# A change to a kernel

A Trainium2 kernel in raw Bass. Each change is traced through the code before it is run; then its result is given, and at the end why.

## The inputs

From the reference program:

~~~python
D_MODEL = 2048
BATCH = 1
SEQ = 256
DEPTH = 1
N_MIXERS = 2
N_META = 16
CONV_WIDTH = 31
HEAD_DIM = 64
N_HEADS = D_MODEL // HEAD_DIM
N_KV_HEADS = N_HEADS // 8
GROUP = N_HEADS // N_KV_HEADS
WINDOW = 128
BLOCK = 128
N_BUCKETS = 32
MAX_DISTANCE = 128
D_FF = ((8 * D_MODEL + 3 * 256 - 1) // (3 * 256)) * 256
QKV_WIDTH = (N_HEADS + 2 * N_KV_HEADS) * HEAD_DIM
RMS_EPS = 1e-6
LN_EPS = 1e-5
NEG_INF = -1e30
CHUNK = 64
CONV_WIDTH_2 = 1024
CONV_K = 3
SGU_WIDTH = 1024
SGU_HEADS = 8
SGU_HEAD_DIM = SGU_WIDTH // SGU_HEADS
SGU_BLOCK = 128
N_BRANCH = 2
IN_COLS = 3 * CONV_WIDTH_2 + 2 * SGU_WIDTH + N_BRANCH * D_MODEL
N_GROUPS = 4
EXPERTS_PER_GROUP = 4
N_EXPERTS = N_GROUPS * EXPERTS_PER_GROUP
TOP_K_INNER = 2
D_EXPERT = D_MODEL // 4
EPS = 1e-6
_drawn_inputs = setup_inputs
def setup_inputs(seed=0):
    out = dict(first_inputs(seed))
    for name, value in second_inputs(seed + 1).items():
        if name != "x":
            out[name + "_2"] = value
    return out
def setup_inputs(seed=0):
    import zlib
    import numpy as np
    out = dict(_drawn_inputs(seed))
    spreads = {}
    factors = {'norm_ffn_post': 3.191,
     'norm_mix_g_2': 3.529,
     'sgu_ln_g_2': 8.0,
     'sgu_ln_b_2': 29.941,
     'sgu_b_s_2': 6.987,
     'norm_ffn_g_2': 4.716,
     'b_router_group_2': 4.571,
     'b_router_expert_2': 64.0,
     'norm_final_g_2': 7.892}
    for name, (base, spread) in spreads.items():
        noise = np.random.default_rng([zlib.crc32(name.encode()), seed]).standard_normal(out[name].shape)
        drawn = base * np.exp(spread * noise) if base else spread * noise
        out[name] = jnp.asarray(drawn.astype(out[name].dtype))
    for name, factor in factors.items():
        out[name] = (out[name] * factor).astype(out[name].dtype)
    return out
~~~

## The kernel

This version passes the check below. Parts that the changes do not touch are left out, as marked.

~~~python
from contextlib import ExitStack, contextmanager
import concourse.bass as bass
from concourse import mybir
ALU = mybir.AluOpType
ACT = mybir.ActivationFunctionType
AX_X = mybir.AxisListType.X
F32 = mybir.dt.float32
F32R = mybir.dt.float32r
BF16 = mybir.dt.bfloat16
I32 = mybir.dt.int32
P = 128
PANEL = 2048
RING = 4
BANK = 512
# ... lines 15 to 17 left out
        self.sem, self.base, self.k = sem, 0, 0
    def mark(self, instruction):
        instruction.then_inc(self.sem, 1)
        self.k += 1
    def wait(self, eng, back=0):
        eng.wait_ge(self.sem, self.base + (self.k - back))
@contextmanager
def rounds(eng, count, *counted):
    before = [t.k for t, _ in counted]
    assert all(isinstance(t.base, int) and t.base == 0 for t, _ in counted)
    with eng.Fori(0, count) as i:
        for t, per in counted:
            t.base = i * per
        yield i
    for (t, per), k in zip(counted, before):
        assert t.k == k + per, (t.k - k, per)
        t.base, t.k = 0, k + per * count
# ... lines 35 to 41 left out
):
    D = x.shape[2]
    T = x.shape[1]
    META = meta_tokens.shape[0]
    TM = META + T
    KT = D // P
    TOK = T // P
    NC = D // BANK
    FF = ffn_w_down.shape[1]
    FT = FF // P
# ... lines 52 to 54 left out
    CW = conv_w_2.shape[2]
    CT = CW // P
# ... lines 57 to 65 left out
    RMS_EPS, LN_EPS, EPS = 1e-6, 1e-5, 1e-6
# ... lines 67 to 69 left out
    A = 0
    B = A + 2 * KT
    C = B + KT
    DN = C + 2 * FT
    ZV = DN + FT
# ... lines 75 to 79 left out
    G = UP + 2 * CT
    MOE = G + KT
# ... lines 82 to 84 left out
    F_C, F_E = 0, 2 * FT
# ... lines 86 to 88 left out
    with ctx:
# ... lines 90 to 92 left out
        def sem(name):
            return ctx.enter_context(nc.semaphore(name))
        BIG = FT * T
        big = sb("big", [P, BIG])
# ... lines 97 to 99 left out
        raw = sb("raw", [P, RING, PANEL])
        whi = sb("whi", [P, 2, PANEL], F32R)
        wlo = sb("wlo", [P, 2, PANEL], F32R)
        xT = sb("xT", [P, KT * 2 * TM], F32R)
        h = sb("h", [P, TOK, D])
        tmp = sb("tmp", [P, TOK, D])
        gB = sb("gB", [P, D])
        act = sb("act", [P, 2, 2, T], F32R)
        vT = sb("vT", [P, 6, P])
        ident = sb("ident", [P, P])
        ones = sb("ones", [P, P])
# ... lines 111 to 113 left out
        wk = sb("wk", [P, 7 * T])
        st = sb("st", [P, 96])
# ... lines 116 to 118 left out
        ps = ctx.enter_context(nc.psum_tensor("ps", [P, 8, BANK], F32))
        xTA = xT[:, :].rearrange("p (k c) -> p k c", k=KT)
        xT5 = xT[:, 0:KT * BANK].rearrange("p (k c) -> p k c", k=KT)
# ... lines 122 to 130 left out
        UT = 2 * KT
        pext_at = (UT + CT) * T
        pext = big[:, pext_at:pext_at + 2 * (T + 2)].rearrange("p (s c) -> p s c", s=2)
        vbuf = tmp[:, 0, :].rearrange("p (t c) -> p t c", t=TOK)
        vmb = tmp[:, 0, :]
        vscr = tmp[:, 1, :]
        yc = tmp[:, 1, :].rearrange("p (k c) -> p k c", k=CT)
        t1 = wk[:, 0:2 * T].rearrange("p (s c) -> p s c", s=2)
        xs = wk[:, 2 * T:5 * T].rearrange("p (s c) -> p s c", s=3)
# ... lines 140 to 154 left out
        V_PRE, V_BIN, V_BDW, V_LG, V_LB, V_FPRE, V_MIX2 = 0, 16, 48, 64, 80, 96, 112
        V_DW = P
        V_CW2 = 5 * P
        vcol = vT[:, :, :].rearrange("p r c -> p (r c)")
# ... lines 159 to 164 stand in the diff
        hi_ready = sem("hi_ready")
        lo_pool = sem("lo_pool")
        lo_ready = sem("lo_ready")
        mm_done = sem("mm_done")
# ... lines 169 to 174 left out
        gain_in = sem("gain_in")
# ... lines 176 to 181 left out
        ssq_ready = sem("ssq_ready")
        root_ready = sem("root_ready")
        var_ready = sem("var_ready")
        scale_ready = sem("scale_ready")
        xn_ready = sem("xn_ready")
        turned = sem("turned")
        xhi_ready = sem("xhi_ready")
        xlo_ready = sem("xlo_ready")
# ... lines 190 to 202 left out
        act_hi = sem("act_hi")
        act_lo = sem("act_lo")
        tok_done = sem("tok_done")
        post_done = sem("post_done")
        feat_half = sem("feat_half")
        feat_free = sem("feat_free")
        sig_c = sem("sig_c")
        hid_ready = sem("hid_ready")
        vsq = sem("vsq")
        varg = sem("varg")
        vsig = sem("vsig")
        v_free = sem("v_free")
# ... lines 215 to 255 left out
        y_lo = sem("y_lo")
        scat_done = sem("scat_done")
# ... lines 258 to 263 stand in the diff
        w_exp_g = w_exp_gate_2.rearrange("l e d f -> (l e d) f")
        w_exp_u = w_exp_up_2.rearrange("l e d f -> (l e d) f")
# ... lines 266 to 268 left out
        def _(sp):
            def panel(n, s, src, rows, first=False):
# ... lines 271 to 276 left out
                dst = raw[:, slot, :].rearrange("p (k c) -> p k c", c=rows)
# ... lines 278 to 297 left out
            with sp.Fori(1, B // 4) as r:
                n = r * 4
                for s in range(4):
# ... lines 301 to 303 left out
                    dst = raw[:, slot, :].rearrange("p (k c) -> p k c", c=P)
# ... lines 305 to 372 left out
        def _(pool):
# ... lines 374 to 382 left out
            with pool.Fori(0, KT // 2) as r:
                n = r * 4
                for s in range(4):
                    pool.wait_ge(hi_ready, n + (s + 1))
                    pool.tensor_tensor(wlo[:, s % 2, :], raw[:, s, :], whi[:, s % 2, :], ALU.subtract).then_inc(lo_pool, 1)
# ... lines 388 to 390 left out
            pool.dma_start(brow[:, GROUPS:GROUPS + EXPERTS], b_router_expert_2).then_inc(bias_in, 16)
            pool.wait_ge(turned, 16)
# ... lines 393 to 400 stand in the diff
            pool.wait_ge(gain_in, 80)
            for t in range(TOK):
                pool.wait_ge(v_norm, t + 1)
                own.mark(pool.tensor_tensor(vbuf[:, t, :], vbuf[:, t, :], gB[:, 0:SW], ALU.mult))
                own.wait(pool)
                pool.tensor_tensor(vbuf[:, t, :], vbuf[:, t, :], gB[:, SW:2 * SW], ALU.add).then_inc(v_ready, 1)
            pool.wait_ge(v_ready, 2)
            pool.dma_start(gB[:, :], norm_ffn_g_2.to_broadcast([P, D])).then_inc(gain_in, 16)
            pool.wait_ge(vm_ready, 4)
            for m in range(CT):
# ... lines 411 to 417 stand in the diff
            own.wait(pool)
            pool.affine_select(out=wsT[:, 0, :], in_=wsT[:, 0, :], compare_op=ALU.is_gt, fill=0.0, base=0,
                               pattern=[[1, P]], channel_multiplier=-1).then_inc(tri_ready, 1)
            pool.wait_ge(mm_done, MOE)
# ... lines 422 to 424 left out
        def _(a):
            own = Tally(act_own)
            fn = nc.scalar.activation
            def hi(n, s):
                if not (isinstance(n, int) and n + s < 2):
                    a.wait_ge(mm_done, n + (s - 1))
                a.wait_ge(raw_in[s % RING], n * 4 + (16 * (s // RING) + 16))
                fn(whi[:, s % 2, :], raw[:, s % RING, :], ACT.Copy).then_inc(hi_ready, 1)
            def root(src, dst, scale, eps):
                fn(dst, src, ACT.Sqrt, bias=eps, scale=scale).then_inc(root_ready, 1)
            def warm(q):
                fn(st[:, WARM + q:WARM + q + 1], st[:, EPS_AT:EPS_AT + 1], ACT.Sqrt)
            def squares(src, t, rows_in=P):
                fn(tiles[0:rows_in, 8 * t:8 * t + 8, :].rearrange("p k c -> p (k c)"), src, ACT.Square,
                   accum_out=st[0:rows_in, SS + t:SS + t + 1]).then_inc(ssq_ready, 1)
# ... lines 440 to 463 left out
            def a_group(g):
                for s in range(4):
# ... lines 466 to 469 left out
                    if s % 2:
                        fn(sgA[:, m, :], ps[:, 4 + s, 0:TM], ACT.Sigmoid,
                           bias=vcol[:, ds(g * 2 + (V_BIN + KT + m), 1)]).then_inc(sig_a, 1)
            def diagonals(g, count):
                a.wait_ge(pe_taps, g * 2 + 2)
                for m in range(2):
                    for q in range(count):
                        tap = TAPS - count + q
                        fn(diag[:, m * KT + q, :], ident[:, :], ACT.Copy,
                           scale=vcol[:, ds(g * 2 + (V_DW + tap * KT + m), 1)]).then_inc(diag_ready, 1)
# ... lines 480 to 508 left out
            for s in range(4):
                if s < 2:
                    silu_tile(0, s)
                if s >= 2:
                    split_act(xs[:, s % 2, :], S_B, s - 2, B + s - 2, (u_ready, s - 1 + 2))
# ... lines 514 to 520 stand in the diff
                    if not last:
                        silu_tile(j, s + 4)
            with a.Fori(0, (KT - 4) // 4) as r:
                j = r * 4
                b_group(j)
# ... lines 526 to 581 stand in the diff
                with a.Fori(0, (count - 4) // 4) as r:
                    j = r * 4
                    group(j)
# ... lines 585 to 595 stand in the diff
            hi(CH, 2)
            for t in range(TOK):
                a.wait_ge(var_ready, 7 + t + 1)
                fn(st[:, RT + t:RT + t + 1], st[:, MV + 2 * t + 1:MV + 2 * t + 2], ACT.Sqrt, bias=st[:, EPS_AT:EPS_AT + 1]).then_inc(root_ready, 1)
            def halves(n0, f0, j, first=False):
                for s in range(4):
                    a.wait_ge(mm_done, j + (n0 + s + 1))
# ... lines 603 to 658 left out
            with a.Fori(0, (KT - 4) // 4) as r:
                j = r * 4
                g_group(j)
            g_group(KT - 4, last=True)
# ... lines 663 to 669 stand in the diff
                fn(tiles[:, 2 * q:2 * q + 2, :].rearrange("p k c -> p (k c)"), ps[:, q, :], ACT.Copy).then_inc(tt_ready, 1)
            a.wait_ge(r_shift, 1)
            fn(st[:, 64:72], st[:, 56:64], ACT.Exp).then_inc(r_exp, 1)
            def gathered(count, q):
                a.wait_ge(gath_done, count + (q + 1))
                fn(tok_rows[:, q * BANK:(q + 1) * BANK], ps[:, 0, :], ACT.Copy).then_inc(rows_ready, 1)
# ... lines 676 to 745 left out
        def _(v):
            own = Tally(dve_own)
            V = nc.vector
            def lo(n, s):
                v.wait_ge(hi_ready, n + (s + 1))
                V.tensor_tensor(wlo[:, s % 2, :], raw[:, s % RING, :], whi[:, s % 2, :], ALU.subtract).then_inc(lo_ready, 1)
# ... lines 752 to 842 left out
            def b_group(j, last=False):
                for s in range(4):
                    if not (last and s >= 2):
# ... lines 846 to 852 stand in the diff
            v.wait_ge(ws_ready, 2)
            V.memset(wsT[HALF:P, :, 0:HALF], 0.0).then_inc(ws_ready, 1)
# ... lines 855 to 879 stand in the diff
            def pre(ssq_at, root_at, gain=None):
                for t in range(TOK):
                    v.wait_ge(ssq_ready, ssq_at + t + 1)
                    v.wait_ge(root_ready, root_at + t + 1)
                    own.mark(V.reciprocal(st[:, RS + t:RS + t + 1], st[:, RT + t:RT + t + 1]))
                    own.wait(v)
                    if gain is None:
                        V.tensor_scalar(tmp[:, t, :], h[:, t, :], st[:, RS + t:RS + t + 1], None, ALU.mult).then_inc(xn_ready, 1)
                    else:
                        v.wait_ge(gain_in, gain)
                        V.scalar_tensor_tensor(out=tmp[:, t, :], in0=h[:, t, :], scalar=st[:, RS + t:RS + t + 1],
                                               in1=gB[:, :], op0=ALU.mult, op1=ALU.mult).then_inc(xn_ready, 1)
            def turn(count, gain, bank):
                for k in range(KT):
                    v.wait_ge(xhi_ready, KT * count + k + 1 + (k + 1) % 2)
                    b = bank + k // 2 % 4
# ... lines 896 to 926 stand in the diff
                with v.Fori(0, (count - 4) // 4) as r:
                    j = r * 4
# ... lines 929 to 948 stand in the diff
                    own.mark(V.bn_stats(st[:, BN + 12 * t + 6 * c:BN + 12 * t + 6 * c + 6], vbuf[:, t, c * BANK:(c + 1) * BANK]))
                own.wait(v)
                V.bn_aggr(st[:, MV + 2 * t:MV + 2 * t + 2], st[:, BN + 12 * t:BN + 12 * t + 12].rearrange("p (a c) -> p a c", a=2)).then_inc(var_ready, 1)
                if t == 0:
                    lo(CH, 2)
                v.wait_ge(root_ready, 10 + t + 1)
                own.mark(V.reciprocal(st[:, RS + t:RS + t + 1], st[:, RT + t:RT + t + 1]))
                own.wait(v)
                V.tensor_scalar(vbuf[:, t, :], vbuf[:, t, :], st[:, MV + 2 * t:MV + 2 * t + 1],
                                st[:, RS + t:RS + t + 1], ALU.subtract, ALU.mult).then_inc(v_norm, 1)
            own.mark(V.memset(pext[:, :, 0:2], 0.0))
            own.wait(v)
# ... lines 961 to 967 stand in the diff
                        v.wait_ge(feat_free, g * 4 + (F_E + s + 5))
                        own.mark(V.tensor_tensor(pext[:, m, 2:T + 2], xs[:, m, :], xs[:, 2, :], ALU.mult))
                        own.wait(v)
                        y = tile_of(yc, g * 2, m)
                        def w(tap):
                            return vcol[:, ds(g * 2 + (V_CW2 + tap * CT + m), 1)]
                        own.mark(V.tensor_scalar(y, pext[:, m, 0:T], w(0), None, ALU.mult))
                        for tap in (1, 2):
                            own.wait(v)
# ... lines 977 to 990 stand in the diff
                    own.mark(V.tensor_tensor(y, y, xs[:, s % 2, :], ALU.mult))
            v.wait_ge(spat_done, 1)
            v.wait_ge(bs_in, 16)
            for b in range(4):
                V.tensor_tensor(vmb[:, b * BANK:(b + 1) * BANK].rearrange("p (h n i) -> p h n i", h=2, n=TOK),
                                ps[:, b, :].rearrange("p (h n i) -> p h n i", h=2, n=TOK),
                                bsB[:, 2 * b:2 * b + 2, :].rearrange("p h (a i) -> p h a i", a=1).to_broadcast([P, 2, TOK, P]),
# ... lines 998 to 1008 stand in the diff
                    own.mark(V.tensor_scalar(t, t, GELU_B, GELU_A, ALU.mult, ALU.add))
                    own.wait(v)
                    V.tensor_tensor(t, t, xs[:, s % 2, :], ALU.mult).then_inc(uarg, 1)
                    v.wait_ge(usig, r * 4 + (s + 1))
                    V.tensor_tensor(tile_of(tiles, r * 4 + UT, s), t, xs[:, s % 2, :], ALU.mult).then_inc(ut_ready, 1)
            v.wait_ge(ut_ready, CT + 2)
            def gt_group(j, last=False):
# ... lines 1016 to 1025 stand in the diff
            for q in range(4):
                src = yc if q < 2 else tiles[:, UT:UT + CT, :]
                k = (q % 2) * 4
                v.wait_ge(pair_hi, q + 1)
                V.tensor_tensor(xT5[:, 4 * q:4 * q + 4, T:2 * T], src[:, k:k + 4, :], xT5[:, 4 * q:4 * q + 4, 0:T],
                                ALU.subtract).then_inc(pair_lo, 1)
# ... lines 1032 to 1050 left out
            def g_rows():
# ... lines 1052 to 1058 left out
                with v.Fori(0, (KT - 4) // 4) as r:
                    j = r * 4
                    group(j)
# ... lines 1062 to 1072 stand in the diff
            for t in range(TOK):
                v.wait_ge(thi_ready, t + 1)
                V.tensor_tensor(tL[:, t, :], tmp[:, t, :], tH[:, t, :], ALU.subtract).then_inc(tlo_ready, 1)
            R = wk[:, 0:512]
            at = [0]
# ... lines 1078 to 1270 left out
        def _(pe):
# ... lines 1272 to 1351 left out
            for q in range(4):
                pe.wait_ge(sq_done, q + 1)
                for k in range(4):
                    at = (q % 2) * 4 * T + k * T
# ... lines 1356 to 1364 left out
            def row_panel(n, s, step):
                pe.wait_ge(hi_ready, n + (s + 1))
                pe.wait_ge(act_hi, step)
                def all_banks(part, w):
                    for t in range(TOK):
                        for c in range(NC):
                            i = mm(ps[:, t * NC + c, :], act[:, s % 2, part, t * P:(t + 1) * P],
                                   w[:, s % 2, c * BANK:(c + 1) * BANK], start=False, stop=True, skip_group_check=True)
                    return i
                all_banks(0, whi)
                pe.wait_ge(act_lo, step)
# ... lines 1376 to 1414 stand in the diff
                    pe.wait_ge(hi_ready, n + (s + 1))
                for k in range(count):
                    at = k * width + part * P
                    if arrival:
                        arrival(k0 + k)
                    mm(ps[:, bank, :], whi[:, s % 2, at:at + P], xT5[:, k0 + k, :], start=(k == 0), stop=False)
                if part == 0:
                    pe.wait_ge(lo_ready, n + (s + 1 - B))
                for k in range(count):
                    at = k * width + part * P
# ... lines 1425 to 1448 stand in the diff
                            for k in range(2):
                                i = mm(ps[:, 2 * t + c, :], xT5[:, 2 * q + k, o * T + t * P:o * T + (t + 1) * P],
                                       w[:, q % 2, k * SW + c * BANK:k * SW + (c + 1) * BANK],
                                       start=False, stop=True, skip_group_check=True)
                    return i
                pe.wait_ge(hi_ready, ZV + q + 1)
# ... lines 1455 to 1462 stand in the diff
            pe.wait_ge(v_ready, 2)
            pe.wait_ge(v_free, 4)
            for hd in range(HEADS):
                for t in range(TOK):
                    at = (hd % 2) * T + t * P
# ... lines 1468 to 1471 left out
            def up_group(j, arrival=None):
                for s in range(4):
                    for b in range(2):
                        i = feature_panel(j + UP, s, j * 2 + (F_UP + 2 * s + b + 1), 4 + (2 * s + b) % 4,
                                          k0=(s % 2) * CT, count=CT, part=b, width=2 * P,
                                          arrival=arrival if s < 2 and b == 0 else None)
                    i.then_inc(mm_done, 1)
            up_group(0, arrival=lambda k: pe.wait_ge(pair_lo, k // 4 + 1))
            with pe.Fori(1, (2 * CT) // 4) as r:
                up_group(r * 4)
            pe.wait_ge(feat_free, F_END + 4)
            pe.wait_ge(vm_ready, 4)
# ... lines 1484 to 1490 stand in the diff
                        i = tr(ps[:, q, k * T + t * P:k * T + (t + 1) * P], tmp[:, t, (2 * q + k) * P:(2 * q + k + 1) * P], ident[:, :])
# ... lines 1492 to 1672 left out
~~~

## The check

Each version is built for the chip and then run in the instruction-level simulator with its race detector on. The run must end, and the outputs must be finite and agree with the reference within bounds. A version can fail by a data race, a semaphore race, a deadlock, NaN or inf, wrong values, a read of memory that it has not written, or a refusal by the build. The simulator fills memory that was never written with NaN and refuses most reads of bytes that still belong to an earlier tile. The race detector takes semaphore waits and drains, with what follows from them, as order. Queue order serves between TensorE's matmuls and transposes, except in the row-tile case below; on another engine it does not order a compute instruction's write after an earlier compute instruction's read, whatever the distance. It also counts as data races, when nothing orders them, two engines on one PSUM bank and 32-partition quadrant, reads included; two matmuls from different row tiles of one tiling mode into one bank and quadrant; and two Pool instructions in which different Q7 cores both read or both write the same 16 partitions, the cores being counted from each operand's start partition. A wait on an engine's compute instruction covers its earlier compute instructions. Most reads of SBUF or PSUM bytes last written under another tensor's name are refused, padding included.

## Change 1, to the kernel above

~~~diff
--- before.py
+++ after.py
@@ -159,6 +159,11 @@
         diag = tmp[:, :, :].rearrange("p t (k c) -> p (t k) c", c=P)
         SSQ, SS, RT, RS, MV, BN, SLOTW = 0, 8, 12, 16, 20, 24, 48
         EPS_AT, LN_EPS_AT, WARM = 88, 89, 90
+        RS2, BIAS2 = 52, 54
+        rsB = (tmp[:, 0, 0:T], big[:, pext_at + 2 * (T + 2):pext_at + 2 * (T + 2) + T])
+        rs_d = tmp[:, 1, 0:T].rearrange("p (t c) -> p t c", t=TOK)
+        assert pext_at + 2 * (T + 2) + T <= BIG
+        usq_scr = big[:, 0:8 * BANK].rearrange("p (b c) -> p b c", b=8)
         OHG = TOK * (GROUPS + EXPERTS) + 2 + 2 * 4 * TOK
         GATE = OHG + 4 * 4 * TOK
         raw_in = [sem(f"raw_in{i}") for i in range(RING)]
@@ -258,6 +263,10 @@
         add_done = sem("add_done")
         fin_ready = sem("fin_ready")
         out_done = sem("out_done")
+        rs_diag = sem("rs_diag")
+        rs_sum = sem("rs_sum")
+        rs_copied = sem("rs_copied")
+        rs_ready = sem("rs_ready")
         act_own = sem("act_own")
         dve_own = sem("dve_own")
         pool_own = sem("pool_own")
@@ -393,8 +402,15 @@
             pool.dma_start(gB[0:1, :], conv_b_out).then_inc(gain_in, 16)
             pool.wait_ge(open_done, 1)
             pool.dma_start(gB[:, :], norm_mix_post.to_broadcast([P, D])).then_inc(gain_in, 16)
+            def lo(n, s):
+                pool.wait_ge(hi_ready, n + s + 1)
+                pool.tensor_tensor(wlo[:, s, :], raw[:, s, :], whi[:, s, :], ALU.subtract).then_inc(lo_pool, 1)
+            lo(C, 0)
+            lo(C, 1)
             pool.wait_ge(post_done, 8)
             pool.dma_start(gB[:, :], norm_ffn_post.to_broadcast([P, D])).then_inc(gain_in, 16)
+            lo(ZV, 0)
+            lo(ZV, 1)
             pool.wait_ge(post_done, 16)
             pool.dma_start(gB[:, 0:SW], sgu_ln_g_2.to_broadcast([P, SW])).then_inc(gain_in, 16)
             pool.dma_start(gB[:, SW:2 * SW], sgu_ln_b_2.to_broadcast([P, SW])).then_inc(gain_in, 16)
@@ -411,7 +427,7 @@
                 pool.wait_ge(ut_ready, m + 1 + 2)
                 pool.tensor_tensor(tiles[:, UT + m, :], tiles[:, UT + m, :], vmb[:, m * T:(m + 1) * T],
                                    ALU.mult).then_inc(ys_ready, 1)
-            pool.wait_ge(xn_ready, 7 + 2)
+            pool.wait_ge(xn_ready, 3 + 2)
             pool.dma_start(gB[:, :], norm_final_g_2.rearrange("(a d) -> a d", a=1).to_broadcast([P, D])).then_inc(gain_in, 16)
             pool.wait_ge(spat_done, 1)
             own.mark(pool.memset(wsT[:, 0, :], 1.0))
@@ -514,7 +530,7 @@
                     silu_tile(0, s)
             def b_group(j, last=False):
                 for s in range(4):
-                    if not (last and s == 3):
+                    if not (last and s >= 2):
                         hi(j + B, s + 2)
                     if not (last and s >= 2):
                         split_act(xs[:, s % 2, :], S_B, s, None, (u_ready, j + (s + 3 + 2)))
@@ -526,56 +542,66 @@
             b_group(KT - 4, last=True)
             def post(q, n):
                 warm(q)
-                for t in range(TOK):
-                    if t == 0:
-                        a.wait_ge(tok_done, q + 1)
+                for b in range(TOK * NC):
+                    if b < TOK * NC - 1:
+                        a.wait_ge(tok_done, 7 * q + b + 1)
                     else:
                         a.wait_ge(mm_done, n)
-                    for c in range(NC):
-                        b = t * NC + c
-                        if b >= 3:
-                            a.wait_ge(ssq_ready, 3 + 10 * q + b - 2)
-                        fn(wk[:, (b % 3) * BANK:(b % 3 + 1) * BANK], ps[:, b, :], ACT.Square,
-                           accum_out=st[:, SSQ + b:SSQ + b + 1]).then_inc(ssq_ready, 1)
-                        if b in (NC, TOK * NC - 1):
-                            u = b // NC - (b == NC)
-                            a.wait_ge(var_ready, 3 + 2 * q + u + 1)
-                            root(st[:, SS + u:SS + u + 1], st[:, RT + u:RT + u + 1], 1.0 / D, st[:, EPS_AT:EPS_AT + 1])
-                pre(3 + 10 * q + 8, 8 * (q + 1), n)
-            def pre(ssq_at, added, n=None):
+                    fn(usq_scr[:, b, :], ps[:, b, :], ACT.Square, accum_out=st[:, SSQ + b:SSQ + b + 1]).then_inc(ssq_ready, 1)
+                    if b in (NC, TOK * NC - 1):
+                        u = b // NC - (b == NC)
+                        a.wait_ge(var_ready, 3 + 2 * q + u + 1)
+                        bias = st[:, BIAS2 + u:BIAS2 + u + 1] if q else st[:, EPS_AT:EPS_AT + 1]
+                        root(st[:, SS + u:SS + u + 1], st[:, RT + u:RT + u + 1], 1.0 / D, bias)
+                hi(n, 0)
+            def row_squares(q, t):
+                a.wait_ge(add_done, 8 * q + NC * (t + 1))
+                fn(tmp[:, t, :], h[:, t, :], ACT.Square, accum_out=st[:, SS + t:SS + t + 1]).then_inc(ssq_ready, 1)
+            def row_roots(q):
+                a.wait_ge(ssq_ready, 3 + 10 * q + 10)
                 for t in range(TOK):
-                    if t and n is not None:
-                        hi(n, 1)
+                    root(st[:, SS + t:SS + t + 1], st[:, RT + t:RT + t + 1], 1.0 / D, st[:, EPS_AT:EPS_AT + 1])
+            def pre(ssq_at, added):
+                for t in range(TOK):
                     a.wait_ge(add_done, added - 4 * (TOK - 1 - t))
                     fn(tmp[:, t, :], h[:, t, :], ACT.Square, accum_out=st[:, SS + t:SS + t + 1]).then_inc(ssq_ready, 1)
                     a.wait_ge(ssq_ready, ssq_at + t + 1)
                     root(st[:, SS + t:SS + t + 1], st[:, RT + t:RT + t + 1], 1.0 / D, st[:, EPS_AT:EPS_AT + 1])
-            def turn(count, gain, bank):
+            def turn(count, gain, bank, n, panels):
                 for k in range(KT):
+                    if k in panels:
+                        hi(n, panels[k])
                     a.wait_ge(turned, KT * count + k + 1 + (k + 1) % 2)
                     b = bank + k // 2 % 4
                     fn(xT5[:, k, 0:T], ps[:, b, k % 2 * T:k % 2 * T + T], ACT.Copy,
                        scale=vcol[:, gain + k:gain + k + 1]).then_inc(xhi_ready, 1)
             post(0, C)
-            turn(1, V_FPRE, 0)
+            turn(1, V_FPRE, 0, C, {4: 1})
+            row_squares(0, 0)
+            hi(C, 2)
+            row_squares(0, 1)
+            row_roots(0)
             def half(f, s, bank):
                 a.wait_ge(feat_free, f + (s + 4 - 1))
                 fn(t1[:, s % 2, :], ps[:, bank, T:2 * T], ACT.Copy).then_inc(feat_half, 1)
-            with a.Fori(0, FT // 2) as g:
+            def c_group(g, first=False):
                 for s in range(4):
                     a.wait_ge(mm_done, g * 4 + (C + s + 1))
                     half(g * 4 + F_C, s, 4 + s)
-                    hi(g * 4 + C, s + 2)
+                    if not (first and s == 0):
+                        hi(g * 4 + C, s + 2)
                     if s % 2:
                         a.wait_ge(feat_free, g * 4 + (F_C + s + 4))
                         a.wait_ge(hid_ready, g * 2 + (s // 2 + 2 - 1))
                         fn(sg[:, s // 2, :], xs[:, s // 2, :], ACT.Sigmoid).then_inc(sig_c, 1)
+            c_group(0, first=True)
+            with a.Fori(1, FT // 2) as g:
+                c_group(g)
             def rows(n0, src, step, count, ready):
                 def group(j, last=False):
                     for s in range(4):
-                        if not (last and s == 3):
+                        if not (last and s >= 2):
                             hi(j + n0, s + 2)
-                        if not (last and s >= 2):
                             split_act(tile_of(src, j, s + 2), step, s, None)
                 for s in range(2):
                     split_act(src[:, s, :], step, s, n0 + s, ready)
@@ -585,11 +611,16 @@
                 return group(count - 4, last=True)
             rows(DN, tiles, S_D, FT, (hid_ready, FT + 2))
             post(1, ZV)
-            turn(2, V_MIX2, 4)
-            for q in range(8):
+            turn(2, V_MIX2, 4, ZV, {8: 1, 12: 2})
+            row_squares(1, 0)
+            row_squares(1, 1)
+            row_roots(1)
+            for q in range(1, 8):
                 hi(ZV, q + 2)
+            a.wait_ge(rs_ready, 2)
             for b in range(4):
-                fn(vscr[:, b * BANK:(b + 1) * BANK], ps[:, b, :], ACT.Square).then_inc(vsq, 1)
+                fn(vscr[:, b * BANK:(b + 1) * BANK], ps[:, b, :], ACT.Square,
+                   scale=st[:, RS2 + b // 2:RS2 + b // 2 + 1]).then_inc(vsq, 1)
             for b in range(4):
                 a.wait_ge(varg, b + 1)
                 fn(vscr[:, b * BANK:(b + 1) * BANK], vscr[:, b * BANK:(b + 1) * BANK], ACT.Sigmoid).then_inc(vsig, 1)
@@ -663,7 +694,7 @@
             warm(4)
             pre(23, 24)
             for t in range(TOK):
-                a.wait_ge(xn_ready, 7 + t + 1)
+                a.wait_ge(xn_ready, 3 + t + 1)
                 fn(tH[:, t, :], tmp[:, t, :], ACT.Copy).then_inc(thi_ready, 1)
             for q in range(8):
                 a.wait_ge(tt_turned, q + 1)
@@ -846,7 +877,7 @@
                         split_act(xs[:, s % 2, :], s, j + (S_B + s + 3))
                     if not last:
                         norm_tile(j, s + 4)
-                    if not (last and s == 3):
+                    if not (last and s >= 2):
                         lo(j + B, s + 2)
                     if not last:
                         silu_tile(j, s + 4)
@@ -855,25 +886,45 @@
             with rounds(v, (KT - 4) // 4, (own, 4)) as r:
                 b_group(r * 4)
             b_group(KT - 4, last=True)
-            def post(q, gain, n):
-                v.wait_ge(gain_in, gain)
-                for t in range(TOK):
-                    if t:
-                        total(q, t)
-                    for c in range(NC):
-                        v.wait_ge(ssq_ready, 3 + 10 * q + NC * t + c + 1)
-                        if c == NC - 1 and t == 0:
-                            total(q, t)
-                        V.tensor_tensor(tmp[:, t, c * BANK:(c + 1) * BANK], ps[:, t * NC + c, :],
-                                        gB[:, c * BANK:(c + 1) * BANK], ALU.mult).then_inc(post_done, 1)
+            def post(q, gain):
+                def gained(b):
+                    v.wait_ge(ssq_ready, 3 + 10 * q + b + 1)
+                    t, c = divmod(b, NC)
+                    V.tensor_tensor(tmp[:, t, c * BANK:(c + 1) * BANK], ps[:, b, :],
+                                    gB[:, c * BANK:(c + 1) * BANK], ALU.mult).then_inc(post_done, 1)
+                def added(t):
                     v.wait_ge(root_ready, 2 + 4 * q + t + 1)
                     own.mark(V.reciprocal(st[:, RS + t:RS + t + 1], st[:, RT + t:RT + t + 1]))
                     own.wait(v)
                     v.wait_ge(post_done, 8 * q + NC * (t + 1))
-                    V.scalar_tensor_tensor(out=h[:, t, :], in0=tmp[:, t, :], scalar=st[:, RS + t:RS + t + 1],
-                                           in1=h[:, t, :], op0=ALU.mult, op1=ALU.add).then_inc(add_done, 4)
-                pre(3 + 10 * q + 8, 2 + 4 * q + 2)
-                lo(n, 1)
+                    for c in range(NC):
+                        hc = h[:, t, c * BANK:(c + 1) * BANK]
+                        V.scalar_tensor_tensor(out=hc, in0=tmp[:, t, c * BANK:(c + 1) * BANK], scalar=st[:, RS + t:RS + t + 1],
+                                               in1=hc, op0=ALU.mult, op1=ALU.add).then_inc(add_done, 1)
+                v.wait_ge(gain_in, gain)
+                for b in range(NC):
+                    gained(b)
+                total(q, 0)
+                gained(NC)
+                gained(NC + 1)
+                added(0)
+                gained(NC + 2)
+                gained(NC + 3)
+                total(q, 1)
+                added(1)
+            def row_scales(q):
+                for t in range(TOK):
+                    v.wait_ge(root_ready, 2 + 4 * q + 2 + t + 1)
+                    V.reciprocal(st[:, RS2 + t:RS2 + t + 1], st[:, RT + t:RT + t + 1]).then_inc(rs_ready, 1)
+                    if q == 0:
+                        V.scalar_tensor_tensor(out=st[:, BIAS2 + t:BIAS2 + t + 1], in0=st[:, RT + t:RT + t + 1], scalar=RMS_EPS,
+                                               in1=st[:, RT + t:RT + t + 1], op0=ALU.mult, op1=ALU.mult)
+                v.wait_ge(rs_ready, 2 * q + 2)
+                for t in range(TOK):
+                    V.tensor_scalar(rs_d[:, t, :], ident[:, :], st[:, RS2 + t:RS2 + t + 1], None, ALU.mult).then_inc(rs_diag, 1)
+            def pool_lo(count):
+                v.wait_ge(lo_pool, count)
+                v.sem_inc(lo_ready, 1)
             def total(q, t):
                 v.wait_ge(ssq_ready, 3 + 10 * q + NC * (t + 1))
                 V.reduce_sum(st[:, SS + t:SS + t + 1], st[:, SSQ + NC * t:SSQ + NC * (t + 1)], AX_X).then_inc(var_ready, 1)
@@ -896,31 +947,47 @@
                     V.scalar_tensor_tensor(out=xT5[:, k, T:2 * T], in0=ps[:, b, k % 2 * T:k % 2 * T + T],
                                            scalar=vcol[:, gain + k:gain + k + 1], in1=xT5[:, k, 0:T],
                                            op0=ALU.mult, op1=ALU.subtract).then_inc(xlo_ready, 1)
-            post(0, 32, C)
+            post(0, 32)
             v.sem_inc(feat_free, 4)
             v.sem_inc(hid_ready, 2)
             turn(1, V_FPRE, 0)
-            def joined(f, s, bank, dst):
+            pool_lo(2 * KT + 1)
+            pool_lo(2 * KT + 2)
+            lo(C, 2)
+            row_scales(0)
+            lo(C, 3)
+            v.wait_ge(rs_sum, 1)
+            own.mark(V.tensor_copy(rsB[0], ps[:, 0, 0:T]))
+            own.wait(v)
+            def joined(f, s, bank, dst, scaled=None):
                 v.wait_ge(feat_half, f + (s + 1))
-                V.tensor_tensor(dst, ps[:, bank, 0:T], t1[:, s % 2, :], ALU.add).then_inc(feat_free, 1)
-            with rounds(v, FT // 2, (own, 2)) as g:
+                ins = V.tensor_tensor(dst, ps[:, bank, 0:T], t1[:, s % 2, :], ALU.add)
+                if scaled is not None:
+                    own.mark(ins)
+                    own.wait(v)
+                    ins = V.tensor_tensor(dst, dst, rsB[scaled], ALU.mult)
+                ins.then_inc(feat_free, 1)
+            def c_group(g, first=False):
                 for s in range(4):
                     if s % 2:
                         v.wait_ge(hid_ready, g * 2 + (s // 2 + 2))
-                    joined(g * 4 + F_C, s, 4 + s, xs[:, 2 if s % 2 else s // 2, :])
-                    lo(g * 4 + C, s + 2)
+                    joined(g * 4 + F_C, s, 4 + s, xs[:, 2 if s % 2 else s // 2, :], scaled=None if s % 2 else 0)
+                    if not (first and s < 2):
+                        lo(g * 4 + C, s + 2)
                     if s % 2:
                         v.wait_ge(sig_c, g * 2 + (s // 2 + 1))
                         own.mark(V.tensor_tensor(sg[:, s // 2, :], sg[:, s // 2, :], xs[:, s // 2, :], ALU.mult))
                         own.wait(v)
                         v.wait_ge(feat_free, g * 4 + (F_C + s + 5))
                         V.tensor_tensor(tile_of(tiles, g * 2, s // 2), sg[:, s // 2, :], xs[:, 2, :], ALU.mult).then_inc(hid_ready, 1)
+            c_group(0, first=True)
+            with rounds(v, FT // 2 - 1, (own, 4)) as g:
+                c_group(g + 1)
             def rows(n0, src, step, count):
                 def group(j, last=False):
                     for s in range(4):
                         if not (last and s >= 2):
                             split_act(tile_of(src, j, s + 2), s, j + (step + s + 3))
-                        if not (last and s == 3):
                             lo(j + n0, s + 2)
                 for s in range(2):
                     split_act(src[:, s, :], s, step + s + 1)
@@ -929,20 +996,29 @@
                     group(j)
                 group(count - 4, last=True)
             rows(DN, tiles, S_D, FT)
-            post(1, 48, ZV)
+            post(1, 48)
             turn(2, V_MIX2, 4)
+            pool_lo(2 * KT + 3)
+            pool_lo(2 * KT + 4)
             for q in range(8):
                 lo(ZV, q + 2)
+                if q == 1:
+                    row_scales(1)
+                if q == 5:
+                    v.wait_ge(rs_sum, 2)
+                    V.tensor_copy(rsB[1], ps[:, 4, 0:T]).then_inc(rs_copied, 1)
             for b in range(4):
                 v.wait_ge(vsq, b + 1)
                 t = vscr[:, b * BANK:(b + 1) * BANK]
                 own.mark(V.tensor_scalar(t, t, GELU_B, GELU_A, ALU.mult, ALU.add))
                 own.wait(v)
-                V.tensor_tensor(t, t, ps[:, b, :], ALU.mult).then_inc(varg, 1)
+                V.scalar_tensor_tensor(out=t, in0=ps[:, b, :], scalar=st[:, RS2 + b // 2:RS2 + b // 2 + 1], in1=t,
+                                       op0=ALU.mult, op1=ALU.mult).then_inc(varg, 1)
             for b in range(4):
                 v.wait_ge(vsig, b + 1)
-                V.tensor_tensor(vbuf[:, b // 2, (b % 2) * BANK:(b % 2 + 1) * BANK],
-                                vscr[:, b * BANK:(b + 1) * BANK], ps[:, b, :], ALU.mult).then_inc(v_free, 1)
+                V.scalar_tensor_tensor(out=vbuf[:, b // 2, (b % 2) * BANK:(b % 2 + 1) * BANK], in0=ps[:, b, :],
+                                       scalar=st[:, RS2 + b // 2:RS2 + b // 2 + 1], in1=vscr[:, b * BANK:(b + 1) * BANK],
+                                       op0=ALU.mult, op1=ALU.mult).then_inc(v_free, 1)
             for t in range(TOK):
                 v.wait_ge(v_free, 2 * t + 2)
                 for c in range(2):
@@ -961,7 +1037,7 @@
             def ch_group(g, first=False):
                 for s in range(4):
                     m = s // 2
-                    joined(g * 4 + F_E, s, 4 + s, xs[:, 2 if s % 2 else m, :])
+                    joined(g * 4 + F_E, s, 4 + s, xs[:, 2 if s % 2 else m, :], scaled=1)
                     if not (first and s == 0):
                         lo(g * 4 + CH, s + 2)
                     if s % 2:
@@ -977,14 +1053,14 @@
                             own.mark(V.scalar_tensor_tensor(out=y, in0=pext[:, m, tap:tap + T], scalar=w(tap), in1=y,
                                                             op0=ALU.mult, op1=ALU.add))
             ch_group(0, first=True)
-            with rounds(v, CT // 2 - 1, (own, 8)) as g:
+            with rounds(v, CT // 2 - 1, (own, 12)) as g:
                 ch_group(g + 1)
             own.wait(v)
-            with rounds(v, CT // 4, (own, 4)) as r:
+            with rounds(v, CT // 4, (own, 8)) as r:
                 for s in range(4):
                     f = F_E + BG - CH
                     own.wait(v, 1)
-                    joined(r * 4 + f, s, 4 + s, xs[:, s % 2, :])
+                    joined(r * 4 + f, s, 4 + s, xs[:, s % 2, :], scaled=1)
                     lo(r * 4 + BG, s + 2)
                     v.wait_ge(feat_free, r * 4 + (f + s + 5))
                     y = tile_of(yc, r * 4, s)
@@ -998,11 +1074,11 @@
                                 ALU.add).then_inc(vm_ready, 1)
             v.sem_inc(ut_ready, 2)
             own.wait(v)
-            with rounds(v, CT // 4, (own, 4)) as r:
+            with rounds(v, CT // 4, (own, 8)) as r:
                 for s in range(4):
                     f = F_E + U - CH
                     v.wait_ge(ut_ready, r * 4 + (s - 1 + 2))
-                    joined(r * 4 + f, s, 4 + s, xs[:, s % 2, :])
+                    joined(r * 4 + f, s, 4 + s, xs[:, s % 2, :], scaled=1)
                     lo(r * 4 + U, s + 2)
                     v.wait_ge(usq, r * 4 + (s + 1))
                     t = sg[:, s % 2, :]
@@ -1016,10 +1092,10 @@
                 for s in range(4):
                     f = F_E + GT - CH
                     v.wait_ge(gate_ready, j + (s - 1 + 2))
-                    joined(j + f, s, 4 + s, xs[:, s % 2, :])
+                    joined(j + f, s, 4 + s, xs[:, s % 2, :], scaled=1)
                     if not (last and s == 3):
                         lo(j + GT, s + 2)
-            with v.Fori(0, (2 * KT - 4) // 4) as r:
+            with rounds(v, (2 * KT - 4) // 4, (own, 4)) as r:
                 gt_group(r * 4)
             gt_group(2 * KT - 4, last=True)
             own.wait(v)
@@ -1062,11 +1138,11 @@
                 group(KT - 4, last=True)
             g_rows()
             for t in range(TOK):
-                if t == 0:
-                    v.wait_ge(tok_done, 3)
-                else:
-                    v.wait_ge(mm_done, MOE)
                 for c in range(NC):
+                    if t * NC + c < TOK * NC - 1:
+                        v.wait_ge(tok_done, 14 + t * NC + c + 1)
+                    else:
+                        v.wait_ge(mm_done, MOE)
                     hc = h[:, t, c * BANK:(c + 1) * BANK]
                     V.tensor_tensor(hc, hc, ps[:, t * NC + c, :], ALU.add).then_inc(add_done, 1)
             pre(23, 12, gain=96)
@@ -1376,39 +1452,53 @@
                 all_banks(1, whi)
                 pe.wait_ge(lo_ready, n + (s + 1 - B))
                 all_banks(0, wlo).then_inc(mm_done, 1)
-            def last_row_panel(n, s, step):
-                pe.wait_ge(hi_ready, n + (s + 1))
-                pe.wait_ge(act_hi, step)
-                pe.wait_ge(act_lo, step)
-                for t in range(TOK):
-                    for part, w in ((0, whi), (1, whi), (0, wlo)):
-                        if w is wlo:
-                            pe.wait_ge(lo_ready, n + (s + 1 - B))
-                        for c in range(NC):
-                            i = mm(ps[:, t * NC + c, :], act[:, s % 2, part, t * P:(t + 1) * P],
-                                   w[:, s % 2, c * BANK:(c + 1) * BANK], start=False, stop=True, skip_group_check=True)
-                    if t == 0:
-                        i.then_inc(tok_done, 1)
-                i.then_inc(mm_done, 1)
+            def last_row_pair(n, step):
+                def part(s, o, w, t, chunks):
+                    for c in chunks:
+                        i = mm(ps[:, t * NC + c, :], act[:, s % 2, o, t * P:(t + 1) * P],
+                               w[:, s % 2, c * BANK:(c + 1) * BANK], start=False, stop=True, skip_group_check=True)
+                    return i
+                for s in (2, 3):
+                    pe.wait_ge(hi_ready, n + (s + 1))
+                    pe.wait_ge(act_hi, step + s + 1)
+                    part(s, 0, whi, 0, range(NC))
+                    pe.wait_ge(act_lo, step + s + 1)
+                    part(s, 1, whi, 0, range(NC))
+                    pe.wait_ge(lo_ready, n + (s + 1 - B))
+                    for c in range(NC):
+                        i = part(s, 0, wlo, 0, (c,))
+                        if s == 3:
+                            i.then_inc(tok_done, 1)
+                for c in range(NC):
+                    for s in (2, 3):
+                        part(s, 0, whi, 1, (c,))
+                        part(s, 1, whi, 1, (c,))
+                        i = part(s, 0, wlo, 1, (c,))
+                        if s == 2 and c == NC - 1:
+                            i.then_inc(mm_done, 1)
+                    i.then_inc(mm_done if c == NC - 1 else tok_done, 1)
             def row_stage(n0, step, count):
                 with pe.Fori(0, (count - 4) // 4) as r:
                     j = r * 4
                     for s in range(4):
                         row_panel(j + n0, s, j + (step + s + 1))
-                for s in range(3):
+                for s in range(2):
                     row_panel(n0 + count - 4, s, step + count - 4 + s + 1)
-                last_row_panel(n0 + count - 4, 3, step + count)
+                last_row_pair(n0 + count - 4, step + count - 4)
             row_stage(B, S_B, KT)
-            def turn(count, bank):
-                pe.wait_ge(xn_ready, 3 + 2 * count)
-                for q in range(KT // 2):
-                    if q >= 4:
-                        pe.wait_ge(xlo_ready, KT * count + 2 * (q - 3))
+            def turn_rows_of(q, i, bank, halves=range(TOK)):
+                for t in halves:
+                    pe.wait_ge(add_done, 8 * q + NC * t + (NC if t == 0 else i // 2 + 1))
                     for k in range(2):
-                        for t in range(TOK):
-                            at = (2 * q + k) * P
-                            i = tr(ps[:, bank + q % 4, k * T + t * P:k * T + (t + 1) * P], tmp[:, t, at:at + P], ident[:, :])
-                    i.then_inc(turned, 2)
+                        at = (2 * i + k) * P
+                        ins = tr(ps[:, bank + i % 4, k * T + t * P:k * T + (t + 1) * P], h[:, t, at:at + P], ident[:, :])
+                if 1 in halves:
+                    ins.then_inc(turned, 2)
+            def scale_rows(count, bank):
+                pe.wait_ge(rs_diag, 2 * count)
+                for t in range(TOK):
+                    i = mm(ps[:, bank, t * P:(t + 1) * P], ones[:, :], rs_d[:, t, :], start=True, stop=True)
+                i.then_inc(rs_sum, 1)
             def feature_panel(n, s, f, bank, k0=0, count=KT, part=0, width=P, arrival=None):
                 pe.wait_ge(feat_free, f)
                 if part == 0:
@@ -1425,24 +1515,59 @@
                     i = mm(ps[:, bank, 0:T], wlo[:, s % 2, at:at + P], xT5[:, k0 + k, 0:T],
                            start=False, stop=(k == count - 1))
                 return i
-            def feature_stage(n0, f0, count, arrival=None):
-                peeled = 1 if arrival else 0
-                for s in range(4 * peeled):
-                    feature_panel(n0, s, f0 + s + 1, 4 + s, arrival=None if s else arrival).then_inc(mm_done, 1)
-                with pe.Fori(peeled, (count) // 4) as r:
+            def feature_stage(n0, f0, count, first=0):
+                for s in range(first, first and 4):
+                    feature_panel(n0, s, f0 + s + 1, 4 + s).then_inc(mm_done, 1)
+                    if s == first:
+                        scale_rows(1, 0)
+                with pe.Fori(1 if first else 0, (count) // 4) as r:
                     j = r * 4
                     for s in range(4):
                         feature_panel(j + n0, s, j + (f0 + s + 1), 4 + s).then_inc(mm_done, 1)
-            turn(1, 0)
-            feature_stage(C, F_C, 2 * FT, arrival=lambda k: pe.wait_ge(xlo_ready, KT + k + 1))
+            def hi_product(s, k):
+                mm(ps[:, 4 + s, :], whi[:, s, k * P:(k + 1) * P], xT5[:, k, :], start=(k == 0), stop=False)
+            for i in range(4):
+                turn_rows_of(0, i, 0, (0,))
+            for i in range(4):
+                turn_rows_of(0, i, 0, (1,))
+            pe.wait_ge(feat_free, F_C + 2)
+            pe.wait_ge(hi_ready, C + 1)
+            for i in range(4, KT // 2):
+                pe.wait_ge(xlo_ready, KT + 2 * (i - 3))
+                turn_rows_of(0, i, 0)
+                hi_product(0, 2 * i - 8)
+                hi_product(0, 2 * i - 7)
+            pe.wait_ge(hi_ready, C + 2)
+            for k in range(KT // 2, KT):
+                pe.wait_ge(xlo_ready, KT + k + 1)
+                hi_product(0, k)
+                hi_product(1, k - KT // 2)
+            for s in range(2):
+                if s:
+                    for k in range(KT // 2, KT):
+                        hi_product(1, k)
+                pe.wait_ge(lo_pool, 2 * KT + s + 1)
+                for k in range(KT):
+                    i = mm(ps[:, 4 + s, 0:T], wlo[:, s, k * P:(k + 1) * P], xT5[:, k, 0:T], start=False, stop=(k == KT - 1))
+                i.then_inc(mm_done, 1)
+            feature_stage(C, F_C, 2 * FT, first=2)
             pe.wait_ge(feat_free, F_E + 4)
             for b in range(8):
                 open_bank(b)
             row_stage(DN, S_D, FT)
-            turn(2, 4)
+            pe.wait_ge(add_done, 8 + NC)
             for b in range(4):
                 open_bank(b)
+            pe.wait_ge(add_done, 8 + NC + 1)
+            for i in range(4):
+                turn_rows_of(1, i, 4)
             for q in range(8):
+                def late_rows(i):
+                    pe.wait_ge(xlo_ready, 2 * KT + 2 * (i - 3))
+                    turn_rows_of(1, i, 4)
+                if q == 1:
+                    late_rows(6)
+                    late_rows(7)
                 def banks(o, w):
                     for t in range(TOK):
                         for c in range(2):
@@ -1455,8 +1580,18 @@
                 pe.wait_ge(xlo_ready, 2 * KT + 2 * q + 2)
                 banks(0, whi)
                 banks(1, whi)
-                pe.wait_ge(lo_ready, ZV + q + 1 - B)
+                if q == 0:
+                    late_rows(4)
+                    late_rows(5)
+                if q < 2:
+                    pe.wait_ge(lo_pool, 2 * KT + 2 + q + 1)
+                else:
+                    pe.wait_ge(lo_ready, ZV + q + 1 - B)
                 banks(0, wlo).then_inc(mm_done, 1)
+                if q == 4:
+                    pe.wait_ge(xlo_ready, 3 * KT)
+                    scale_rows(2, 4)
+            pe.wait_ge(rs_copied, 1)
             feature_stage(CH, F_E, 2 * CT)
             feature_stage(BG, F_E + BG - CH, CT)
             pe.wait_ge(ws_ready, 3)
@@ -1484,7 +1619,7 @@
             for b in range(8):
                 open_bank(b)
             row_stage(G, S_G, KT)
-            pe.wait_ge(xn_ready, 7 + 2)
+            pe.wait_ge(xn_ready, 3 + 2)
             for q in range(8):
                 for k in range(2):
                     for t in range(TOK):
~~~

### Trace

1. Hunks in order.
- Setup: `RS2, BIAS2 = 52, 54` in `st`; `rsB` in `tmp[:,0]` and `big`; `rs_d` in `tmp[:,1]`; `usq_scr` in `big`; four semaphores.
- Pool: `lo(C,0..1)` and `lo(ZV,0..1)` on `lo_pool`; final gain wait 9 becomes 5.
- ScalarE: last groups skip `hi` at s>=2; `post` squares into `usq_scr`; `row_squares`, `row_roots`; `hi` moved into `turn`; `c_group`; scaled `vsq`.
- VectorE: `post` in eight chunks, `add_done` by 1; `row_scales`, `pool_lo`, scaled `joined`, tally constants.
- VectorE G adds wait per bank.
- TensorE: `last_row_pair`, transposes of `h`, `scale_rows`, interleaved C and ZV starts.

2. Constants and space. FT=44, so BIG=11264; `pext_at`=(32+8)*256=10240; `rsB[1]` covers 10756..11011, below 11264. `usq_scr` ends at 4096. A=0, B=32, C=48, DN=136, ZV=180, CH taken as ZV+8.

3. Arithmetic. Are unnormalised rows compensated? In C the even panels are scaled by `rsB[0]` and the odd ones are not, so the down projection lacks one factor rs. With y = rs*z, the post norm is z/sqrt(mean z² + eps/rs²). `BIAS2` = RT*eps*RT, which is eps/rs². It is written after `reciprocal` t and before `rs_diag`; ScalarE reads it after `var_ready` of q=1, a later VectorE increment. In the v path, `scale=RS2` inside Square, then `ps*RS2*t` and `ps*RS2*sig`, reproduce GELU of the scaled value. CH, BG, U and GT all pass `scaled=1`. This closes.

4. `last_row_pair` counts. t=0, s=3 gives 4 `tok_done`; t=1 gives 3 more, then `mm_done`. Panel 2's `mm_done` sits on (s=2, c=3), panel 3's on (s=3, c=3): two in total. Seven `tok_done` per stage match `7*q+b+1` and `14+t*NC+c+1`. Bank c is final when its s=3 `wlo` matmul ends, since panel 2's t=0 parts precede it. Could the third stage's unprinted ScalarE group call `hi` for MOE panel 0 too early? That waits `mm_done` MOE-1, attached to panel 2's last matmul of all, so `whi` slot 0 is free; the final pair needs nothing after it. How that group is written is left out, but neither form breaks.

5. `post`. ScalarE at b=4 waits `var_ready` 3+2q+1; VectorE reaches `total(q,0)` after `gained(0..3)`, needing ssq 3+10q+4, already given. `added(0)` needs the root issued at b=4, and `gained(4)`, `gained(5)` need squares 4 and 5, which need only TensorE. At b=7 the wait is for `total(q,1)`, reached after `gained(7)`. No cycle. `usq_scr` overwrites tiles: `tok_done` 7q+1 follows the `act_lo` wait for step+4, hence the last tile split on both engines.

6. Statistics slots. Does `row_squares` overwrite `SS` under a root's read? It waits `add_done` 8q+4(t+1), and `added(t)` waited that root. `row_roots` waits ssq 13 (23 for q=1). `RT` was read by the reciprocal before `add_done`. The counts end at ssq 23, root 10 before the LN roots and 12 after, `var_ready` 7, `add_done` 16+8: all equal the constants that remain. `xn_ready` loses two pairs, so 7 becomes 3 at all three printed users.

7. Transposes of `h`, q=0. t=0 waits `add_done` 4; banks 0-3 were read by `gained(0..3)`, and `added(0)` waited `post_done` 4. t=1 waits 5+i//2; pair i lies in chunk i//2. For i=4..7, `xlo_ready` KT+2(i-3) frees the bank. `turned` increments only with t=1. For q=1, banks 4-7 follow `add_done` 13, behind `post_done` 16; banks 0-3 reopen after 12. Banks 4 and 5 for `hi_product` follow `feat_free` 2, incremented after `added(1)` waited `post_done` 8.

8. C start. `hi(C,0)` ends `post`; `hi(C,1)` at k=4 waits `mm_done` C. Pool waits `hi_ready` C+1, C+2; `lo_pool` goes 33, 34. `hi_product(0,2i-8)` at i=4 uses k=0,1 with `xlo_ready` KT+2; i=7 uses 6,7. Then k=8..15 for slot 0 with 0..7 for slot 1, then 8..15. Each bank starts once. `hi(C,2)` waits `mm_done` C+1, given after `lo_pool` 33. VectorE's `lo(C,2)` follows; PE panel 2 needs that, then `scale_rows` needs `rs_diag` 2, from `row_scales(0)`, placed before `lo(C,3)`. `lo(C,3)` needs `hi(C,3)`: ScalarE `c_group` s=1 issues it after `mm_done` C+2 and `feat_free` 4, before its wait on `feat_free` 5. No cycle. Skipped `hi`/`lo` calls are each replaced once.

9. `lo_ready` now rises by a sequencer increment. Could it outrun an unfinished `lo`? Before `pool_lo`, VectorE has passed waits on the finished row stage, so earlier ones completed; it also waited `lo_pool`. Later increments are VectorE's in order. The SP ring's free wait is left out; completion behind `lo_ready` or `mm_done` would cover Pool's read either way.

10. `rs_d`, `rsB[0]`. Both overlay the junk squares in `tmp`; `row_scales` waits both roots, hence both squares. Bank 0 for the sum is free after `xlo_ready` KT+16. Two starts in one bank clear bits, not data, by the Trainium skill's PSUM page, and their columns are disjoint. Post(1) overwrites `rsB[0]` on the same engine: the last scaled read is covered by the `feat_free` wait at s=3. PE's `rs_d` read is covered by `rs_sum` 1.

11. ZV. `hi(ZV,2)` at k=12 waits `mm_done` ZV+1. PE q=0 does i=0..3, then late rows 4,5 (xlo 34, 36), then `lo_pool` 35: it needs only k up to 11's inputs, so it finishes. q=1 turns 6,7 first, needing xlo 38, 40. Pool's 36 comes from `hi(ZV,1)` at k=8. Pool's gain DMA waits do not block these. `row_scales(1)` follows `lo(ZV,3)`; `hi(ZV,3)` follows `row_roots(1)`. PE after q=4 waits `rs_diag` 4; VectorE at q=5 first needs `hi(ZV,7)`, so `mm_done` ZV+6, which is after `scale_rows` and does not wait on the copy. Closed.

12. `a.wait_ge(rs_ready, 2)`: the q=1 reciprocals raise it to 4, so 2 was met in C. Does ScalarE then read an old `RS2`, or overwrite `rs_d`? The preceding `hi(ZV,9)` waits `mm_done` ZV+8; PE issued those matmuls after waiting `rs_diag` 4 and after `scale_rows(2,4)`. `rs_diag` 4 follows both reciprocals. The wait is weak, but the order holds by that chain.

13. `rsB[1]`: written at q=5, `rs_copied` gates CH on PE, which leads through `mm_done` and `feat_half` to `joined`, ordering the read. Bank 4 is likewise free. `rsB[1]` lies beyond `pext` and UT tiles.

14. Tallies: C 2 scaled + 2 = 4; CH 4+8=12; BG 4+4; U 4+4; GT 4. BG's `own.wait(v, 1)` still leaves only the previous product outstanding. All equal the asserts.

15. Every count closes. The riskiest access is ScalarE's `RS2` read behind the stale `rs_ready` 2, closed by `hi(ZV,9)` with `pe.wait_ge(rs_diag, 2 * count)`. What remains is in omitted lines, such as other uses of `st` 52..55. The forecast is a pass.

Verdict before the run: it passes the check (chance of passing: 84 in 100).

### Result

The version passed the check. It also gave the right result on a Trainium2 chip.

## Why change 1 passed

A near version failed with a data race:

~~~text
PsumBankConflict: PSUM bank conflict (core 0): Activation READ(ps) and the earlier DVE READ(ps) both use PSUM bank 0, partitions 0-31, and nothing orders them: the earlier instruction is DVE instruction #589 and engine Activation is only synchronized with DVE instructions through #588.
Prior Instruction I-4025 : DVE TensorTensor wait:S[tok_done]>=1 out=[dt.float32@tmp_set:[[4096, 128], [1, 512]]] in=[dt.float32@ps_set:[[4096, 128], [1, 512]], dt.float32@gB_set:[[2048, 128], [1, 512]]] op=AluOpType.mult  update:S[post_done]++1
[cut]
~~~

From that version to this one (the hunks that bear on the fault; 5 others are left out):

~~~diff
--- before.py
+++ after.py
@@ -890,8 +889,5 @@
             def post(q, gain):
                 def gained(b):
-                    if b < TOK * NC - 1:
-                        v.wait_ge(tok_done, 7 * q + b + 1)
-                    else:
-                        v.wait_ge(mm_done, (C, ZV)[q])
+                    v.wait_ge(ssq_ready, 3 + 10 * q + b + 1)
                     t, c = divmod(b, NC)
                     V.tensor_tensor(tmp[:, t, c * BANK:(c + 1) * BANK], ps[:, b, :],
~~~

Both ScalarE and VectorE read each post-norm PSUM bank: ScalarE in `fn(usq_scr[:, b, :], ps[:, b, :], ACT.Square, ...)`, VectorE in `gained(b)`. The rule in the check, and on the Trainium skill's PSUM page, is that two engines on one bank and quadrant conflict, reads included.

Here `gained(b)` waits `ssq_ready, 3 + 10 * q + b + 1`, which the Square of bank b itself increments. So VectorE reads bank b only after ScalarE has finished with it, and ScalarE is on later banks.

The near version waited on `tok_done, 7 * q + b + 1` in `gained`, the same event ScalarE waits on. Both reads then followed TensorE but nothing ordered them against each other. The message names DVE #589, a TensorTensor with `wait:S[tok_done]>=1` and `update:S[post_done]++1`: this is `gained(0)` with q=0. The Activation instruction is not identified; it is likely the Square of bank 0.

The new `ssq_ready` wait makes no cycle: the `var_ready` wait at b=4 needs `total(q, 0)`, whose four squares come earlier. The moved `hi` and late transposes do not bear on the message. On a chip the PSUM page reports an error and wrong read data for such overlap; the near version was not run there.

The trace in hindsight. No step decided this risk. Step 5 walked the same `ssq_ready` waits only for deadlock and never asked whether the Square and `gained(b)` share a bank unordered; step 15 named ScalarE's `RS2` read as riskiest instead. The pass was reached with that risk unclosed. Step 5 is also false in "which need only TensorE": Square 5 sits behind ScalarE's wait `var_ready` 3+2q+1 at b=4, met by `total(q, 0)`, so there is still no cycle. The other counts hold on recount, among them `xlo_ready` 34, 36, 38, 40 and `lo_pool` 35, 36. Step 4 on the third stage's ScalarE group and step 9 on the SP ring rested on left-out lines; the simulator result settles both for the checker.

To carry over. When ScalarE and VectorE both read a PSUM bank that TensorE filled and a change touches their waits, check that one engine's read comes after the other's read of that same bank is known complete, by a wait on that read or by what follows from other waits and drains, since two waits on the same TensorE increment alone order neither read against the other.
